# A change to a kernel

A Trainium2 kernel in raw Bass. Each change is traced through the code before it is run; then its result is given, and at the end why.

## The inputs

From the reference program:

~~~python
D_MODEL = 1024
BATCH = 1
SEQ = 1024
DEPTH = 1
DEC_BATCH = 8
DEC_SEQ = 4
PAST_LEN = 4096
PAGE_SIZE = 128
MIX_WIDTH = D_MODEL
NSA_WIDTH = MIX_WIDTH // 2
POOL_WIDTH = MIX_WIDTH - NSA_WIDTH
HEAD_DIM = 64
N_HEADS = NSA_WIDTH // HEAD_DIM
N_KV_HEADS = 2
GROUP = N_HEADS // N_KV_HEADS
ROPE_DIM = HEAD_DIM // 4
ROPE_THETA = 500000.0
CMP_BLOCK = 32
CMP_STRIDE = 16
CMP_HIDDEN = 256
SLC_BLOCK = 64
TOPK_BLOCKS = 16
WINDOW = 512
Q_BLOCK = 128
POOL_WINDOWS = (2, 4, 8, 16)
POOL_GROUP_WIDTH = POOL_WIDTH // len(POOL_WINDOWS)
POOL_STATE = max(POOL_WINDOWS) - 1
D_FF = 2816
RMS_EPS = 1e-6
FORCE_SCORE = 1e4
NEG_INF = -1e30
ATTN_SCALE = HEAD_DIM ** -0.5
KV_WIDTH = 2 * N_KV_HEADS * HEAD_DIM
OFF_KV_CMP = NSA_WIDTH
OFF_KV_SLC = OFF_KV_CMP + KV_WIDTH
OFF_KV_WIN = OFF_KV_SLC + KV_WIDTH
OFF_GATE = OFF_KV_WIN + KV_WIDTH
OFF_POOL = OFF_GATE + 3 * N_HEADS
IN_WIDTH = OFF_POOL + POOL_WIDTH
kernel_name = 'nsa_pool_macaron_hybrid_step'
~~~

The reference program's inputs, by name, type and shape:

~~~text
x_prompt: float32 [1, 1024, 1024]
x_sample: float32 [8, 4, 1024]
cache_kv_cmp: float32 [1, 320, 128, 2, 2, 64]
cache_kv_slc: float32 [1, 320, 128, 2, 2, 64]
page_table: int32 [8, 32]
state_kv_win: float32 [1, 8, 512, 2, 2, 64]
state_pool: float32 [1, 8, 15, 512]
n_ffn1: float32 [1, 1024]
w_ffn1_gate: float32 [1, 1024, 2816]
w_ffn1_up: float32 [1, 1024, 2816]
w_ffn1_down: float32 [1, 2816, 1024]
n_mix: float32 [1, 1024]
w_in: float32 [1, 1024, 1816]
w_cmp_k1: float32 [1, 2048, 256]
w_cmp_k2: float32 [1, 256, 64]
pe_cmp_k: float32 [1, 32, 64]
w_cmp_v1: float32 [1, 2048, 256]
w_cmp_v2: float32 [1, 256, 64]
pe_cmp_v: float32 [1, 32, 64]
w_pool: float32 [1, 4, 128, 128]
pool_scale: float32 [1, 512]
w_out: float32 [1, 1024, 1024]
n_ffn2: float32 [1, 1024]
w_ffn2_gate: float32 [1, 1024, 2816]
w_ffn2_up: float32 [1, 1024, 2816]
w_ffn2_down: float32 [1, 2816, 1024]
n_final: float32 [1024]
~~~

## The kernel

This version passes the check below. Parts that the changes do not touch are left out, as marked.

~~~python
from contextlib import ExitStack
import numpy as np
import concourse.bass as bass
from concourse import mybir
F32 = mybir.dt.float32
F32R = mybir.dt.float32r
I32 = mybir.dt.int32
ACT = mybir.ActivationFunctionType
ALU = mybir.AluOpType
AX = mybir.AxisListType
P = 128
BANK = 512
D_MODEL, SEQ, DEC_BATCH, DEC_SEQ = 1024, 1024, 8, 4
LOWS_AHEAD = 3
PAST_LEN, PAGE, WINDOW = 4096, 128, 512
N_SAMPLE = DEC_BATCH * DEC_SEQ
T = SEQ + N_SAMPLE
CHUNKS = 3
CH = T // CHUNKS
KT = D_MODEL // P
TT = SEQ // P + 1
D_FF = 2816
FT = D_FF // P
HD, N_HEADS, N_KV, GROUP = 64, 8, 2, 4
NSA_WIDTH, POOL_WIDTH, KV_WIDTH = 512, 512, 256
OFF_CMP, OFF_SLC, OFF_WIN, OFF_GATE = 512, 768, 1024, 1280
OFF_POOL = OFF_GATE + 3 * N_HEADS
IN_WIDTH = OFF_POOL + POOL_WIDTH
CMP_STRIDE, CMP_HIDDEN, CMP_BLOCK = 16, 256, 32
SLC_BLOCK = 64
POOL_WINDOWS = (2, 4, 8, 16)
POOL_STATE = 15
# ... lines 33 to 37 left out
        self.sem, self.n = sem, 0
# ... lines 39 to 44 left out
class Mem:
    def __init__(self, nc):
        self.nc, self.serial, self.stage_sems, self.ended_sems = nc, 0, [], []
    def sem(self, name):
        self.stage_sems.append(self.lasting_sem(name))
        return self.stage_sems[-1]
    def lasting_sem(self, name):
        self.serial += 1
        return self.nc.alloc_semaphore(name=f"{name}_{self.serial}")
# ... lines 54 to 62 left out
    def sb(self, stack, name, shape, dt=F32, side=None):
        self.serial += 1
        return stack.enter_context(self.nc.sbuf_tensor(f"{name}_{self.serial}", shape, dt, side=side))
    def ps(self, stack, name, shape=(P, BANK)):
        self.serial += 1
        return stack.enter_context(self.nc.psum_tensor(f"{name}_{self.serial}", list(shape), F32))
def product3(pe, out, w_hi, w_lo, x_hi, x_lo, first, last, onto=False):
# ... lines 70 to 74 left out
class LateNorm:
    def __init__(self, mem, scope, late_scope, K, name, side=None, lasting=False, folded=(), bare=False):
        self.K, self.folded = K, folded
        self.gain = mem.sb(scope, name + "_gain", [P, KT], side=side)
# ... lines 79 to 81 left out
        sem = mem.lasting_sem if lasting else mem.sem
        self.gain_in = sem(name + "_gain_in")
# ... lines 84 to 93 left out
    def load(self, sp, gain):
        sp.dma_start(self.gain[:], gain).then_inc(self.gain_in, 16)
    def square(self, act, xT, c):
        for k in range(0, KT, KT // 2):
            if c:
# ... lines 99 to 107 stand in the diff
        act.wait_ge(self.var_done, c + 1)
        act.activation(self.inv[:, chunk(c)], self.var_of(c), ACT.Sqrt).then_inc(self.root_done, 1)
    def folds(self, c):
# ... lines 111 to 133 left out
    def low(self, dve, xT, h_hi, h_lo, c, ks=range(KT)):
        dve.wait_ge(self.gain_in, 16)
        for k in ks:
            dve.wait_ge(self.hi_done, KT * c + k + 1)
            dve.scalar_tensor_tensor(h_lo[:, k, chunk(c)], xT[:, k, chunk(c)], self.gain[:, k:k + 1],
                                     h_hi[:, k, chunk(c)].bitcast(F32), ALU.mult, ALU.subtract).then_inc(self.lo_done, 1)
# ... lines 140 to 155 left out
class FinishRows:
    def __init__(self, mem, scope, K, xT, gain_row, y_prompt, y_sample):
        self.K, self.xT, self.gain_row, self.targets = K, xT, gain_row, (y_prompt, y_sample)
        self.gain = mem.sb(scope, "fin_gain", [P, D_MODEL])
# ... lines 160 to 162 left out
        self.gain_in, self.turned = mem.sem("fin_gain_in"), mem.sem("fin_turned")
# ... lines 164 to 177 left out
    def load(self, sp):
        sp.dma_start(self.gain[:], self.gain_row.to_broadcast([P, D_MODEL])).then_inc(self.gain_in, 16)
    def store(self, sp, t):
# ... lines 181 to 184 left out
        target = self.targets[0][t * P:t * P + n, :] if t < TT - 1 else self.targets[1]
        sp.dma_start(target, self.y[t][0:n, :]).then_inc(self.out_sem[t], 16)
    def wait_stored(self, sp):
        for sem in self.out_sem:
# ... lines 189 to 223 left out
    def invert_and_left(self, dve, t):
# ... lines 225 to 236 left out
        width = BANK if self.shared(t) else D_MODEL
        dve.scalar_tensor_tensor(y[0:n, 0:width], self.banks[t][0:n, 0:width], inv, self.gain[0:n, 0:width],
                                 ALU.mult, ALU.mult).then_inc(self.left_done, 1)
class TokenNorm:
    def __init__(self, mem, scope, early_scope, name, K, sums, inv):
        self.K, self.sums, self.inv = K, sums, inv
# ... lines 243 to 281 left out
    def take(self, act, i):
        first, last = 4 * P * i, min(4 * P * (i + 1), T)
        act.wait_ge(self.spread_done, min(4 * (i + 1), TT))
        act.activation(self.inv[:, first:last], self.banks[i][:, 0:last - first], ACT.Copy).then_inc(self.taken, 1)
def stage_ffn(nc, mem, K, xT, gain, w_gate, w_up, w_down, name, b_sum, copies=(), copied=None,
              ahead=None, finish=None, prepared=None):
    PAIRS = FT // 2
    KH = KT // 2
# ... lines 290 to 292 left out
    PLAIN_FORMS = (0, 4, 6, 7)
    PLACE_OF = {0: (0, 0), 4: (KH, 0), 5: (KH, 1), 6: (0, 1), 1: (0, 2), 3: (KH, 2)}
    HIGH_ORDER, LOW_ORDER = (1, 2, 3, 6), (2, 1, 3, 6)
    SUM_OF = {1: (0, 1), 2: (1, 2), 3: (0, 3), 5: (1, 4)}
# ... lines 297 to 301 left out
    wd_v = w_down.rearrange("(f p) n -> p f n", p=P)
    def order_of(q):
# ... lines 304 to 311 stand in the diff
        inv = norm.inv
        if finish:
            with ExitStack() as fin_scope:
                gain_row, y_prompt, y_sample, others_stored = finish
                fin = FinishRows(mem, fin_scope, K, xT, gain_row, y_prompt, y_sample)
        w_hi = mem.sb(scope, name + "_w_hi", [P, 4, KH, P], F32R)
# ... lines 318 to 325 left out
        with ExitStack() as landing:
            last_sum = mem.sb(landing, name + "_last_sum", [P, KH, CH])
        last_lo = mem.sb(scope, name + "_last_lo", [P, KH, CH], F32R)
        last_hi = mem.sb(scope, name + "_last_hi", [P, KH, CH], F32R)
        with ExitStack() as after:
            next_sq = mem.sb(after, name + "_next_sq", [P, KT, CH])
# ... lines 332 to 340 stand in the diff
            wd_raw = flat_w[:, 0:2 * D_MODEL].rearrange("p (s n) -> p s n", s=2)
            spare_temp = flat_w[:, 2 * D_MODEL:2 * D_MODEL + CH]
            wd_lo = wd_lo[:, 0:2 * D_MODEL].rearrange("p (s n) -> p s n", s=2)
        else:
            with ExitStack() as landing:
                wd_raw = mem.sb(landing, name + "_wd_raw", [P, 2, D_MODEL])[:]
            wd_lo = mem.sb(scope, name + "_wd_lo", [P, 2, D_MODEL], F32R)[:]
# ... lines 348 to 350 left out
        norm.tmp = above
        doubles = [mem.ps(scope, f"{name}_bank{i}", (P, 2 * BANK)) for i in range(4)]
        singles = [x[:, i * BANK:(i + 1) * BANK] for x in doubles for i in range(2)]
        bank_1, bank_6, bank_5, bank_7, bank_gate, bank_up = [x[:, 0:CH] for x in singles[2:8]]
        down_bank = [x[:, 0:CH] for x in singles[0:4]]
# ... lines 356 to 363 stand in the diff
                                                mem.sem(name + "_b_hi_done"), mem.sem(name + "_b_lo_done"))
        s_hi_done, s_lo_done = mem.sem(name + "_s_hi_done"), mem.sem(name + "_s_lo_done")
# ... lines 366 to 412 left out
        with nc.Block() as block:
            @block.gpsimd
            def _(pool):
                if copies:
                    pool.wait_ge(raw_landed[1][1], 32)
                for target, source in copies:
                    pool.dma_start(target, source).then_inc(copied, 16)
                if finish:
                    pool.wait_ge(fin.gain_in, 16)
# ... lines 422 to 425 left out
            def _(sp):
                def load_half(v, j, k, split):
                    if v:
                        sp.wait_ge(w_lo_done, 8 * v - 16 + split if v > 2 else 4 * v - 3 + 2 * j + k // KH)
                    sp.dma_start(gu_raw[:, j, k:k + KH], (wg_v, wu_v)[j][:, k:k + KH, v, :]).then_inc(
                        raw_landed[j][k // KH], 16)
                def load_raw(v):
                    load_half(v, 0, 0, 4)
                    load_half(v, 0, KH, 6)
                    load_half(v, 1, 0, 7)
                    load_half(v, 1, KH, 8)
                def load_down(q):
# ... lines 438 to 446 stand in the diff
                    if q + 1 < PAIRS:
                        load_raw(2 * q + 2)
                if finish:
                    sp.wait_ge(product_done, event(FT, 0))
                    fin.load(sp)
# ... lines 452 to 456 left out
                if ahead:
# ... lines 458 to 460 left out
                    sp.dma_start(next_load[0], next_load[1]).then_inc(next_landed, 16)
                    sp.wait_ge(next_norm.gain_in, 16)
            @block.scalar
            def _(act):
                def high_w(v, i):
# ... lines 466 to 468 left out
                    else:
                        act.wait_ge(raw_landed[RAW_OF[i][0]][RAW_OF[i][1] // KH], 16 * v + 16)
                    if n >= 4:
                        act.wait_ge(product_done, form_used(n - 4))
                    act.activation(w_hi[:, n % 4], form(i), ACT.Copy).then_inc(w_hi_done, 1)
                def scale(i, c, k0):
                    whole = operand(i)[0]
                    act.wait_ge(norm.gain_in, 16)
# ... lines 477 to 480 left out
                def high_b(i, count):
                    act.wait_ge(b_made, count)
                    whole, high, _ = operand(i)
                    act.activation(high, whole, ACT.Copy).then_inc(b_hi_done, 1)
                def high_s(k0):
                    for k in range(k0, k0 + KH):
                        act.activation(s_hi[:, k], xT[:, k, chunk(2)], ACT.Copy,
                                       scale=norm.gain[:, k:k + 1]).then_inc(s_hi_done, 1)
# ... lines 489 to 491 left out
                def high_a(g, c):
                    act.wait_ge(act_done[c], g + 1)
# ... lines 494 to 503 stand in the diff
                    token_norm.diagonals(act)
                high_s(0)
                high_s(KH)
                if prepared:
                    norm.square(act, xT, 2)
# ... lines 509 to 603 left out
            def _(dve):
                def sum_w(v, i):
                    gate_1, gate_2, up_1, up_2 = gu_raw[:, 0, 0:KH], gu_raw[:, 0, KH:KT], gu_raw[:, 1, 0:KH], gu_raw[:, 1, KH:KT]
                    at, count = SUM_OF[i]
# ... lines 608 to 629 left out
                def low_b(i):
                    whole, high, low = operand(i)
                    dve.wait_ge(b_hi_done, HIGH_ORDER.index(i) + 1)
                    dve.wait_ge(b_made, READ_BY[i])
                    dve.tensor_tensor(low, whole, high.bitcast(F32), ALU.subtract).then_inc(b_lo_done, 1)
# ... lines 635 to 642 left out
                def activate(g, c, up, ready, count):
                    dve.wait_ge(silu_scaled[c], g + 1)
                    dve.wait_ge(ready, count)
                    dve.tensor_tensor(gate_of[c], gate_of[c], up, ALU.mult).then_inc(act_done[c], 1)
# ... lines 647 to 661 left out
                def down_low(q):
                    dve.wait_ge(wd_hi_done, q + 1)
                    dve.tensor_tensor(wd_lo, wd_raw, wd_hi[:].bitcast(F32), ALU.subtract).then_inc(wd_split, 1)
                def first_tile():
# ... lines 666 to 674 stand in the diff
                    low_s(0)
                    low_s(KH)
                    if prepared:
# ... lines 678 to 691 left out
                    if prepared:
                        norm.invert(dve, 2)
                    activate(0, 1, bank_7, product_done, event(0, 4))
                    plain_gate(0, 2, bank_gate, 5)
# ... lines 696 to 701 stand in the diff
                    low_w(1, 7)
                    low_a(0, 2)
                def second_tile():
                    if not prepared:
# ... lines 706 to 838 left out
            def _(pe):
# ... lines 840 to 844 left out
                def strassen(g, i, which, out, opens):
                    if g == 2 and which in LOW_ORDER:
                        pe.wait_ge(b_lo_done, LOW_ORDER.index(which) + 1)
                    _, high, low = operand(which)
# ... lines 849 to 861 left out
                def first_tile():
                    for c in range(CHUNKS):
                        for j, bank in enumerate(((bank_1, bank_5, bank_gate)[c], (bank_6, bank_7, bank_up)[c])):
                            for k in range(KT):
# ... lines 866 to 872 left out
                                high, low = ((s_hi[:, k, :], s_lo[:, k, :]) if c == 2 else
# ... lines 874 to 883 left out
                def second_tile():
                    for slot in range(4):
                        j, half = slot // 2, slot % 2
                        pe.wait_ge(w_lo_done, 4 + slot + 1)
                        for c in (1, 0, 2):
# ... lines 889 to 891 left out
                            for part in range(KH):
                                k = KH * half + part
                                high, low = ((s_hi[:, k, :], s_lo[:, k, :]) if c == 2 else
# ... lines 895 to 989 left out
def stage_compress_prompt(nc, mem, K, packed, w1_first, w1_second, w2, bias, kc_out, vc_out, constants, narrow,
# ... lines 991 to 995 left out
    UNITS = KT // 2
    with ExitStack() as scope:
# ... lines 998 to 1005 left out
        rows = [mem.sb(scope, f"cp_rows{j}", [P, CMP_HIDDEN]) for j in range(2)]
# ... lines 1007 to 1014 left out
        turned, x_hi_done, x_ready = mem.sem("cp_turned"), mem.sem("cp_x_hi_done"), mem.sem("cp_x_ready")
# ... lines 1016 to 1020 left out
        with nc.Block() as block:
# ... lines 1022 to 1085 left out
            def _(pe):
# ... lines 1087 to 1133 left out
                for q in range(UNITS):
                    turn(0, q)
                pe.wait_ge(zeroed, 1)
                hidden_of(0, after_first)
                hidden_of(1, after_second)
# ... lines 1139 to 1145 stand in the diff
    SLOTS = CMP_BLOCK // CMP_STRIDE
# ... lines 1147 to 1152 stand in the diff
    TOTAL = NS * UNITS
    LAST = (NS - 1) * UNITS
    GELU_AFTER, SECOND_AFTER = AHEAD + 1, AHEAD + 2
# ... lines 1156 to 1158 left out
    turn_list, place = [], {}
# ... lines 1160 to 1174 left out
        place[x] = i
        taken_by_dve.append((taken_by_dve[-1] if i else 0) + (x[0] != "x" or x[2] == 0))
    with ExitStack() as scope:
        raw = trunk[:].rearrange("p k t -> p (k t)")[:, 0:2 * ROW].rearrange("p (h n) -> p h n", h=2)
        with ExitStack() as x_scope:
            x_in = [mem.sb(x_scope, f"cs_x_in{i}", [P, D_MODEL]) for i in range(XRING)]
        page_int = mem.sb(scope, "cs_page_int", [N_PAGES, NS], I32)
        page_float = mem.sb(scope, "cs_page_float", [N_PAGES, NS])
# ... lines 1183 to 1189 stand in the diff
        w1_lo = [mem.sb(scope, f"cs_w1_lo{j}", [P, 3, KT, CMP_HIDDEN], F32R) for j in range(2)]
        w2_sb = mem.sb(scope, "cs_w2", [P, 2, NF, HD])
        pe_sb = mem.sb(scope, "cs_pe", [P, 2, SLOTS * KT])
        x = [mem.sb(scope, f"cs_x{i}", [P, 3, WIDTH + 2]) for i in range(RING)]
        x_hi = [mem.sb(scope, f"cs_x_hi{i}", [P, 3, WIDTH + 2], F32R) for i in range(RING)]
        x_lo = [mem.sb(scope, f"cs_x_lo{i}", [P, 3, WIDTH + 2], F32R) for i in range(RING)]
# ... lines 1196 to 1203 stand in the diff
        index_landed, pages_ready = mem.sem("cs_index_landed"), mem.sem("cs_pages_ready")
        rows_done, rows_ready = mem.sem("cs_rows_done"), mem.sem("cs_rows_ready")
        w_landed = [mem.sem(f"cs_w_landed{j}") for j in range(2)]
        pe_landed, w2_landed = mem.sem("cs_pe_landed"), mem.sem("cs_w2_landed")
        raw_landed = [[mem.sem(f"cs_raw_landed{i}{h}") for h in range(2)] for i in range(2)]
        x_landed = [mem.sem(f"cs_x_landed{i}") for i in range(XRING)]
# ... lines 1210 to 1212 left out
        packed_done, turned, turn_taken = mem.sem("cs_packed_done"), mem.sem("cs_turned"), mem.sem("cs_turn_taken")
        x_half_taken, x_squared = mem.sem("cs_x_half_taken"), mem.sem("cs_x_squared")
        odd_done, x_hi_done = mem.sem("cs_odd_done"), mem.sem("cs_x_hi_done")
        diff_lo_done, odd_lo_done = mem.sem("cs_diff_lo_done"), mem.sem("cs_odd_lo_done")
# ... lines 1217 to 1223 stand in the diff
            return tile[:, m, 0:WIDTH].rearrange("p (g n) -> p g n", g=N_KV)
        mem.begin_stage()
        with nc.Block() as block:
            @block.sync
            def _(sp):
                def load_x(t):
                    if t < XRING:
                        sp.wait_ge(turned, place[("c", LAST + KT - 1)] + 1)
                    else:
                        sp.wait_ge(turned, place[("x", t - XRING, 1)] + 1)
                        sp.wait_ge(x_squared, t - XRING + 1)
                    if t < TT - 1:
                        sp.dma_start(x_in[t % XRING][:], x_prompt[t * P:(t + 1) * P, :]).then_inc(x_landed[t % XRING], 16)
                    else:
# ... lines 1238 to 1245 stand in the diff
                for j in range(2):
                    if j == 1:
                        for target, rows in constants:
                            sp.dma_start(target, rows).then_inc(constants_landed, 16)
                        for i in range(2):
                            sp.dma_start(pe_sb[:, i], pe_cols[i]).then_inc(pe_landed, 16)
                        for h in range(2):
                            sp.wait_ge(raw_landed[0][h], 16)
# ... lines 1254 to 1257 left out
                for b in range(NS - 2):
                    save(b)
# ... lines 1260 to 1268 stand in the diff
                    pool.tensor_tensor(whole[j][:, ODD, k0:k1], whole[j][:, 0, k0:k1], whole[j][:, 1, k0:k1],
                                       ALU.add).then_inc(w_summed, 1)
# ... lines 1271 to 1275 left out
                def gather(b, h):
                    if b:
                        pool.wait_ge(packed_done, 4 * b - 1 + h)
                    pool.indirect_dma_start(raw[:, h], None, source,
                                            bass.IndirectOffsetOnAxis(ap=rows_of[:, h, b:b + 1], axis=0)
                                            ).then_inc(raw_landed[b % 2][h], 16)
# ... lines 1282 to 1296 left out
            def _(act):
                def high_w1(j, k0, k1):
                    for m in range(3):
                        last = act.activation(w1_hi[j][:, m, k0:k1], whole[j][:, m, k0:k1], ACT.Copy)
                    last.then_inc(w_hi_done, 1)
                def pack(b, j, h):
                    act.wait_ge(raw_landed[b % 2][h], 16 * (b // 2 + 1))
# ... lines 1304 to 1310 stand in the diff
                    else:
                        act.wait_ge(mm_done, n // KT * (KT - 1) + n % KT + 1)
                def take_odd(n):
                    i, s = place[("c", n)], n % RING
                    act.wait_ge(turned, i + 1)
                    if n >= RING:
                        act.wait_ge(odd_lo_done, n - RING + 1)
                    act.activation(chunks_of(x[s], ODD), both(turn_bank[i % 2])[:, 1], ACT.Copy).then_inc(odd_done, 1)
                def high_x(n):
                    i, s = place[("c", n)], n % RING
                    act.wait_ge(turn_taken, taken_by_dve[i])
                    if n >= RING:
                        read(n - RING)
                    act.activation(x_hi[s][:], x[s][:], ACT.Copy).then_inc(x_hi_done, 1)
                def take_shared(b, j):
                    for f in range(NF):
# ... lines 1327 to 1329 left out
                        act.activation(shared[:, f], sum_bank[f][ODD][:, 0:WIDTH].rearrange("p (g n) -> p g n", g=N_KV),
                                       ACT.Copy).then_inc(shared_done, 1)
                def take_x_half(t):
                    i = place[("x", t, 1)]
                    rows = P if t < TT - 1 else N_SAMPLE
                    act.wait_ge(turned, i + 1)
                    act.activation(trunk[:, 4:8, t * P:t * P + rows],
                                   turn_bank[i % 2][:].rearrange("p (k n) -> p k n", k=4)[:, :, 0:rows],
                                   ACT.Copy).then_inc(x_half_taken, 1)
                def square_x(t):
                    rows = P if t < TT - 1 else N_SAMPLE
                    act.wait_ge(x_landed[t % XRING], 16 * (t // XRING + 1))
# ... lines 1342 to 1381 left out
            def _(dve):
# ... lines 1383 to 1387 left out
                def low_w1(j, k0, k1):
                    for m in range(3):
                        last = dve.tensor_tensor(w1_lo[j][:, m, k0:k1], whole[j][:, m, k0:k1],
                                                 w1_hi[j][:, m, k0:k1].bitcast(F32), ALU.subtract)
                    last.then_inc(w_split, 1)
                def take_chunks(n):
# ... lines 1394 to 1406 left out
                    dve.tensor_tensor(chunks_of(x[s], DIFF_ODD)[:, :, 0:PAIRS - 1], even[:, :, 1:PAIRS],
                                      odd[:, :, 0:PAIRS - 1], ALU.subtract).then_inc(turn_taken, 1)
# ... lines 1409 to 1413 left out
                def take_x(t):
                    i = place[("x", t, 0)]
                    rows = P if t < TT - 1 else N_SAMPLE
                    dve.wait_ge(turned, i + 1)
                    dve.tensor_copy(trunk[:, 0:4, t * P:t * P + rows],
                                    turn_bank[i % 2][:].rearrange("p (k n) -> p k n", k=4)[:, :, 0:rows]
                                    ).then_inc(turn_taken, 1)
                def add(b, j):
                    if 2 * b + j > 0:
                        dve.wait_ge(turned, place[("o", *divmod(2 * b + j - 1, 2))] + 1)
                    for f in range(NF):
# ... lines 1425 to 1432 left out
                        for m in (DIFF_EVEN, DIFF_ODD):
                            dve.wait_ge(sum_done, 3 * (NF * (2 * b + j) + f) + m + 2)
                            dve.tensor_tensor(hidden[:, f].rearrange("p g (n e) -> p e g n", e=2)[:, m],
                                              sum_bank[f][m][:, 0:WIDTH].rearrange("p (g n) -> p g n", g=N_KV),
                                              shared[:, f], ALU.add).then_inc(added, 1)
                def take_out(b, j):
                    i = place[("o", b, j)]
                    dve.wait_ge(turned, i + 1)
# ... lines 1441 to 1447 stand in the diff
                for h in range(2):
                    last = dve.tensor_scalar(rows_of[:, h], sum_bank[0][0][:, 0:NS], chunk_sb[:, h:h + 1], None, ALU.add)
                last.then_inc(rows_ready, 1)
                dve.wait_ge(constants_landed, 16 * len(constants))
                dve.tensor_scalar(pages[:], pages[:], 0, page_limit, ALU.max, ALU.min)
# ... lines 1453 to 1475 left out
            def _(pe):
                def room(i):
                    if i >= 2:
# ... lines 1479 to 1481 left out
                        else:
                            pe.wait_ge(turn_taken, taken_by_dve[i - 2])
                    return turn_bank[i % 2]
                def turn_chunks(n):
                    b, u = divmod(n, UNITS)
                    j, k = divmod(u, KT)
                    bank = room(place[("c", n)])
# ... lines 1489 to 1495 stand in the diff
                    tr.then_inc(turned, 1)
                def turn_x(t, half):
                    bank = room(place[("x", t, half)])
                    n = P if t < TT - 1 else N_SAMPLE
                    if half == 0:
                        pe.wait_ge(x_landed[t % XRING], 16 * (t // XRING + 1))
# ... lines 1502 to 1505 left out
                    tr.then_inc(turned, 1)
                def multiply(n):
                    b, u = divmod(n, UNITS)
                    j, k = divmod(u, KT)
                    s, first, last = n % RING, k == 0, k == KT - 1
# ... lines 1511 to 1515 left out
                    for f in range(NF):
                        for i, m in enumerate((ODD, DIFF_EVEN, DIFF_ODD)):
# ... lines 1518 to 1523 left out
                            width = WIDTH + 2 if b == 0 and m != ODD else WIDTH
# ... lines 1525 to 1561 left out
def stage_project(nc, mem, K, trunk, gain, w_in, z, z_sample, uT, outs, constants, state_pool, w_pool,
# ... lines 1563 to 1567 left out
    for first in range(0, OFF_POOL, QUARTER):
# ... lines 1569 to 1579 left out
    UNITS = [(i, m, c) for i in range(2) for m in range(2) for c in range(CHUNKS)]
    U = len(UNITS)
    UNITS += [(i, t, None) for i in range(2, len(GROUPS)) for t in range(TT)]
    at = {u: n for n, u in enumerate(UNITS)}
# ... lines 1584 to 1588 left out
    NS = DEC_BATCH * POOL_STATE
    maps_behind = {(2, 5): 0, (2, 8): 1, (3, 2): 2, (3, 6): 3}
    with ExitStack() as scope:
        norm.sq, norm.tmp = z[:, 0:KT, OFF_CMP:OFF_CMP + CH], z[:, 1, 864:864 + CH]
# ... lines 1593 to 1610 left out
        w_used, ahead, cmp_stored = mem.sem("in_w_used"), mem.sem("in_ahead"), mem.sem("in_cmp_stored")
# ... lines 1612 to 1617 left out
        landed, turned, rows_taken = mem.sem("pl_landed"), mem.sem("pl_turned"), mem.sem("pl_rows_taken")
# ... lines 1619 to 1627 left out
        with nc.Block() as block:
            @block.sync
            def _(sp):
                def load(i):
                    if i:
                        sp.wait_ge(w_split, KT * i)
                    at_column = 0
                    for start, n in GROUPS[i]:
                        sp.dma_start(w_raw[:, :, at_column:at_column + n],
                                     w_view[:, :, start:start + n]).then_inc(w_landed, 16)
                        at_column += n
# ... lines 1639 to 1657 left out
            def _(pool):
# ... lines 1659 to 1671 left out
                for n, (key, off) in enumerate((("cmp", OFF_CMP), ("slc", OFF_SLC), ("win", OFF_WIN))):
                    pool.wait_ge(rotated, n + 1)
                    pool.wait_ge(z_taken, TAKEN[group_with(off + KV_WIDTH - 1)])
                    first = 0 if key != "win" else (SEQ - WINDOW) // P
# ... lines 1676 to 1685 left out
            def _(act):
                def high(i):
                    n = WIDTHS[i]
                    if i == 0:
                        act.wait_ge(first_landed, 16)
                    else:
                        act.wait_ge(w_landed, LANDED[i])
                    for k in range(KT):
                        if i and k < KT - 1:
                            act.wait_ge(w_used, (KT - 1) * (i - 1) + k + 1)
                        elif i:
                            act.wait_ge(done, last_of[i - 1] + 1)
                        act.activation(w_hi[:, k, 0:n], w_raw[:, k, 0:n], ACT.Copy).then_inc(w_hi_done, 1)
# ... lines 1699 to 1740 left out
                def low(i):
                    n = WIDTHS[i]
                    for k in range(KT):
                        dve.wait_ge(w_hi_done, KT * i + k + 1)
                        dve.tensor_tensor(w_lo[:, k, 0:n], w_raw[:, k, 0:n], w_hi[:, k, 0:n].bitcast(F32),
                                          ALU.subtract).then_inc(w_split, 1)
# ... lines 1747 to 1923 left out
def stage_attend_prompt(nc, mem, K, z, kcp, vcp, mixT, saved_rows, loads_ahead, ahead, rows_out, copied,
# ... lines 1925 to 1934 left out
    RING = 2
# ... lines 1936 to 1960 left out
    at = {x: i for i, x in enumerate(order)}
# ... lines 1962 to 1993 left out
        turn_bank = [mem.ps(scope, f"at_turn_bank{i}") for i in range(2)]
        out_bank = [mem.ps(scope, f"at_out_bank{i}") for i in range(2)]
        kc_step, kc_ready = mem.sem("at_kc_step"), mem.sem("at_kc_ready")
        rows_saved, spread_landed = mem.sem("at_rows_saved"), mem.sem("at_spread_landed")
        dup_ready, turned, hi_done, split = (mem.sem("at_dup_ready"), mem.sem("at_turned"),
                                             mem.sem("at_hi_done"), mem.sem("at_split"))
# ... lines 2000 to 2073 left out
                def high(x):
                    i = at[x]
                    bank = turn_bank[i % 2]
                    act.wait_ge(turned, i + 1)
                    if x[0] == "k":
                        _, _, b, half = x
                        act.activation(kT_hi[:, b, half * BANK:(half + 1) * BANK], bank[:], ACT.Copy).then_inc(hi_done, 1)
                    elif x[0] == "q":
                        act.activation(q_split[:, x[1] % 2], bank[:].rearrange("p (r n) -> p r n", r=GROUP),
                                       ACT.Copy, scale=SCALE).then_inc(hi_done, 1)
                    elif x[0] == "v":
                        v, rows = products[x], rows_of(x)
                        if v >= RING:
                            act.wait_ge(pv_done, v - RING + 1)
                        act.activation(turned_hi[v % RING][0:rows, :], bank[0:rows, :], ACT.Copy).then_inc(hi_done, 1)
                    else:
                        if x[1]:
                            act.wait_ge(rows_saved, 16 * x[1])
                        act.activation(factor_rows[:], bank[0:ROWS, 0:P], ACT.Copy).then_inc(hi_done, 1)
# ... lines 2093 to 2138 left out
                def low(x):
                    i = at[x]
                    bank = turn_bank[i % 2]
                    dve.wait_ge(hi_done, i + 1)
                    if x[0] == "k":
                        _, _, b, half = x
                        out = (slice(None), b, slice(half * BANK, (half + 1) * BANK))
                        dve.tensor_tensor(kT_lo[out], bank[:], kT_hi[out].bitcast(F32), ALU.subtract).then_inc(split, 1)
                    elif x[0] == "q":
                        low_half = q_split[HD:2 * HD, x[1] % 2]
                        dve.scalar_tensor_tensor(
                            low_half, bank[HD:2 * HD, :].rearrange("p (r n) -> p r n", r=GROUP), SCALE,
                            low_half.bitcast(F32), ALU.mult, ALU.subtract).then_inc(split, 1)
                    elif x[0] == "v":
                        v, rows = products[x], rows_of(x)
                        dve.tensor_tensor(turned_lo[v % RING][0:rows, :], bank[0:rows, :],
                                          turned_hi[v % RING][0:rows, :].bitcast(F32), ALU.subtract).then_inc(split, 1)
                        if x in behind:
                            scale(*behind[x])
                    else:
                        dve.engine_nop().then_inc(split, 1)
# ... lines 2160 to 2347 left out
def stage_attend_sample(nc, mem, K, z_s, pages, cache_slc, state_win, kc, vc, gate, win_mask, ahead,
                        ahead_count, mixT, w_out, w_out_raw, w_out_landed, state_ahead, state_ahead_landed, vc_landed,
                        mask_landed):
    NP = PAST_LEN // PAGE
    HB = 2
    RQ = DEC_BATCH // HB
# ... lines 2354 to 2357 left out
    GP = BANK // P
    KG = NP // GP
    RING = 4
# ... lines 2361 to 2365 left out
    STEPS = ([("w", 0, None)] + [("p", 0, g) for g in range(5)] + [("w", 1, None)]
# ... lines 2367 to 2373 left out
    UNITS = [2 if kind == "w" else 1 for kind, _, _ in STEPS]
# ... lines 2375 to 2407 left out
        out_rows = [mem.sb(scope, f"as_out_rows{h}", [P, P]) for h in range(HB)]
# ... lines 2409 to 2819 left out
def stage_out_project(nc, mem, K, trunk, x_saved, w_out, w_raw_all, w_landed, mix_hi, mix_lo, norm, gain,
# ... lines 2821 to 2825 left out
    with ExitStack() as scope:
# ... lines 2827 to 2830 left out
        norm.sq = spare[:, 0:KT * CH].rearrange("p (k n) -> p k n", k=KT)
        norm.tmp = spare[:, KT * CH:(KT + 1) * CH]
# ... lines 2833 to 2839 left out
        with nc.Block() as block:
# ... lines 2841 to 2861 left out
            def _(act):
                def high(m):
                    act.wait_ge(w_landed[m % AHEAD], 16 * (m // AHEAD + 1))
                    act.activation(w_hi[m][:], w_raw[m % AHEAD], ACT.Copy).then_inc(w_hi_done, 1)
# ... lines 2866 to 2887 left out
            def _(dve):
                def low(m):
                    dve.wait_ge(w_hi_done, m + 1)
                    dve.tensor_tensor(w_lo[m][:], w_raw[m % AHEAD], w_hi[m][:].bitcast(F32),
                                      ALU.subtract).then_inc(w_split, 1)
# ... lines 2893 to 2955 left out
def stage_copy(nc, mem, pairs):
    copied = mem.sem("copied")
    with nc.Block() as block:
        @block.sync
        def _(sp):
            for target, source in pairs:
                sp.dma_start(target, source).then_inc(copied, 16)
            sp.wait_ge(copied, 16 * len(pairs))
def trunk_step(nc, x_prompt, x_sample, cache_cmp, cache_slc, page_table, state_win, state_pool,
# ... lines 2965 to 2971 left out
    kc_saved = nc.dram_tensor("kc_saved", [P, DEC_BATCH, PAST_LEN // CMP_STRIDE], F32).ap()
    vc_saved = nc.dram_tensor("vc_saved", [P, DEC_BATCH, 2, P], F32).ap()
# ... lines 2974 to 2980 left out
    with ExitStack() as whole:
        mem = Mem(nc)
        K = {"ident": mem.sb(whole, "ident", [P, P]), "ones": mem.sb(whole, "ones", [P, P])}
        pages = mem.sb(whole, "pages", [1, DEC_BATCH * n_pages], I32)
# ... lines 2985 to 2995 stand in the diff
                         state_win[0, b].rearrange("t c g d -> t (c g d)")[DEC_SEQ:WINDOW, :]) for b in range(DEC_BATCH)]
        state_copies.append((new_pool_sample[0, :, 0:POOL_STATE - DEC_SEQ, :], state_pool[0, :, DEC_SEQ:POOL_STATE, :]))
        states_copied = mem.lasting_sem("states_copied")
        projection = whole.enter_context(ExitStack())
        h_hi = mem.sb(projection, "in_h_hi", [P, KT, T], F32R, side="right")
        with ExitStack() as landing:
            f1_b_sum = mem.sb(landing, "f1_b_sum", [P, KT, T], side="right")
        h_lo = mem.sb(projection, "in_h_lo", [P, KT, T], F32R, side="right")
        in_norm = LateNorm(mem, projection, projection, K, "in", "right", True, (0,))
        with ExitStack() as landing:
            f1_wd_lo = mem.sb(landing, "f1_wd_lo", [P, KT * OFF_POOL // 4], F32R, side="right")
        in_w_raw = mem.sb(projection, "in_w_raw", [P, KT, OFF_POOL // 4], side="right")
        in_first_landed = mem.lasting_sem("in_first_landed")
# ... lines 3009 to 3016 stand in the diff
            with ExitStack() as scope_z:
                z = mem.sb(scope_z, "z", [P, TT, OFF_POOL])
                kcp = mem.sb(scope_z, "kcp", [P, SEQ // CMP_STRIDE])
                vcp = mem.sb(scope_z, "vcp", [P, P])
                for name, width in (("ident16", P), ("diagonal", P), ("edge", P), ("blocks", 120)):
                    K[name] = mem.sb(scope_z, name, [P, width], BF16)
                K["has_block"] = mem.sb(scope_z, "has_block", [P, 1])
                with ExitStack() as scope:
                    uT = mem.sb(scope, "uT", [P, 4, T])
                    packed = uT[:].rearrange("p k t -> p (k t)")[:, 0:CMP_STRIDE * KV_WIDTH].rearrange(
                        "p (j g s d) -> p j g s d", j=2, g=N_KV, s=CMP_STRIDE)
                    packed = [packed[:, j] for j in range(2)]
                    w1_ahead = trunk[:, 0:4, :].rearrange("p k t -> p (k t)")[:, 0:2 * KT * CMP_HIDDEN].rearrange(
                        "p (s k f) -> p s k f", s=CMP_BLOCK // CMP_STRIDE, k=KT)
                    with ExitStack() as inner:
                        for name, shape in (("cos", [P, TT, 8]), ("sin", [P, TT, 8]), ("inv_count", [P, 4, 16])):
                            K[name] = mem.sb(inner, name, shape)
                        constants = [(K["cos"][:], c_cos), (K["sin"][:], c_sin), (K["inv_count"][:], c_inv_count)]
# ... lines 3035 to 3052 left out
                gate = mem.sb(late, "gate", [P, 2, 3], side="right")
# ... lines 3054 to 3092 left out
            f2_landed = [[mem.lasting_sem(f"f2_{matrix}_landed{h}") for h in range(2)] for matrix in ("gate", "up")]
# ... lines 3094 to 3099 left out
        stage_ffn(nc, mem, K, trunk, n_ffn2, w2_gate[0], w2_up[0], w2_down[0], "f2", f2_b_sum,
                  prepared=(f2_h_hi, f2_h_lo, f2_norm, f2_gu_raw, f2_landed),
# ... lines 3102 to 3159 left out
        args.append(nc.dram_tensor(name, a.shape, mybir.dt.from_np(a.dtype), kind="ExternalInput").ap())
    for i, shape in enumerate(_OUTS):
# ... lines 3162 to 3165 left out
~~~

## The check

Each version is built for the chip and then run in the instruction-level simulator with its race detector on. The run must end, and the outputs must be finite and agree with the reference within bounds. A version can fail by a data race, a semaphore race, a deadlock, NaN or inf, wrong values, a read of memory that it has not written, or a refusal by the build. The simulator fills memory that was never written with NaN and refuses most reads of bytes that still belong to an earlier tile.

## Change 1, to the kernel above

~~~diff
--- before.py
+++ after.py
@@ -99,9 +99,9 @@
                 act.wait_ge(self.sum_done, 2 * c if c - 1 in self.folded else 2 * c - 1 + (k > 0))
             act.activation(self.sq[:, k:k + KT // 2], xT[:, k:k + KT // 2, chunk(c)],
                            ACT.Square).then_inc(self.sq_done, 1)
-    def high(self, act, xT, h_hi, c):
+    def high(self, act, xT, h_hi, c, ks=range(KT)):
         act.wait_ge(self.gain_in, 16)
-        for k in range(KT):
+        for k in ks:
             act.activation(h_hi[:, k, chunk(c)], xT[:, k, chunk(c)], ACT.Copy,
                            scale=self.gain[:, k:k + 1]).then_inc(self.hi_done, 1)
     def root(self, act, c):
@@ -304,8 +304,8 @@
         return (1, 0, 2) if q < PAIRS - 1 else (0, 1, 2)
     with ExitStack() as scope:
         if ahead:
-            h_hi, h_lo, next_norm, next_gain, next_w, wd_lo, next_load, next_landed, token_sums = ahead
-            norm = LateNorm(mem, scope, scope, K, name, bare=True)
+            h_hi, h_lo, next_norm, next_gain, next_w, wd_lo, next_load, next_landed, token_sums, first = ahead
+            norm, gu_raw, w_sum, first_landed, rows_saved = first
             norm.inv, norm.var = next_norm.inv, next_norm.var
         else:
             h_hi, h_lo, norm, gu_raw, first_landed = prepared
@@ -332,9 +332,8 @@
         s_hi = mem.sb(scope, name + "_s_hi", [P, KT, CH], F32R)
         s_lo = mem.sb(scope, name + "_s_lo", [P, KT, CH], F32R)
         wd_hi = mem.sb(scope, name + "_wd_hi", [P, 2, D_MODEL], F32R)
-        w_sum = mem.sb(scope, name + "_w_sum", [P, 2, KH, P])
-        if not prepared:
-            gu_raw = mem.sb(scope, name + "_gu_raw", [P, 2, KT, P])
+        if prepared:
+            w_sum = mem.sb(scope, name + "_w_sum", [P, 2, KH, P])
         spare_temp = None
         if ahead:
             flat_w = next_w[:].rearrange("p k n -> p (k n)")
@@ -356,8 +355,7 @@
         sum_bank = singles[0]
         if ahead:
             token_norm.banks = (singles[0], singles[1], singles[0])
-        raw_landed = first_landed if prepared else [[mem.sem(f"{name}_{matrix}_landed{h}") for h in range(2)]
-                                                    for matrix in ("gate", "up")]
+        raw_landed = first_landed
         w_summed, w_hi_done, w_lo_done = (mem.sem(name + "_w_summed"), mem.sem(name + "_w_hi_done"),
                                           mem.sem(name + "_w_lo_done"))
         scaled, b_made, b_hi_done, b_lo_done = (mem.sem(name + "_scaled"), mem.sem(name + "_b_made"),
@@ -438,9 +436,6 @@
                     if q:
                         sp.wait_ge(down_done, DOWNS * q)
                     sp.dma_start(wd_raw, wd_v[:, 2 * q:2 * q + 2, :]).then_inc(wd_landed, 16)
-                if not prepared:
-                    norm.load(sp, gain)
-                    load_raw(0)
                 for q in range(PAIRS):
                     load_down(q)
                     load_raw(2 * q + 1)
@@ -494,10 +489,10 @@
                     if g >= 2:
                         act.wait_ge(down_done, DOWNS * (g // 2))
                     act.activation(a_hi[:, g % 2, chunk(c)], gate_of[c], ACT.Copy).then_inc(a_hi_done[c], 1)
-                if not prepared:
-                    norm.high(act, xT, h_hi, 0)
-                for i in PLAIN_FORMS:
+                for n, i in enumerate(PLAIN_FORMS):
                     high_w(0, i)
+                    if not prepared and n < 2:
+                        norm.high(act, xT, h_hi, 0, range(KH * n, KH * n + KH))
                 if not prepared:
                     token_norm.root(act)
                     norm.high(act, xT, h_hi, 1)
@@ -666,9 +661,10 @@
                     dve.wait_ge(norm.gain_in, 16)
                     if not prepared:
                         token_norm.mean_square(dve)
-                        norm.low(dve, xT, h_hi, h_lo, 0)
-                    for i in PLAIN_FORMS:
+                    for n, i in enumerate(PLAIN_FORMS):
                         low_w(0, i)
+                        if not prepared and n < 2:
+                            norm.low(dve, xT, h_hi, h_lo, 0, range(KH * n, KH * n + KH))
                     if not prepared:
                         token_norm.invert(dve)
                         norm.low(dve, xT, h_hi, h_lo, 1)
@@ -696,6 +692,8 @@
                     low_a(0, 1)
                     low_w(1, 0)
                     low_w(1, 4)
+                    if not prepared:
+                        dve.wait_ge(rows_saved, 32 * (DEC_BATCH // 2))
                     rescale(0, 2)
                     activate(0, 2, bank_up, product_done, event(0, 6))
                     low_w(1, 6)
@@ -1139,7 +1137,8 @@
                 flip(1)
                 second(1)
 def stage_compress_sample(nc, mem, K, page_rows, spread, chunk_of, source, w1, w2, pe_cols, bias, kc_saved, vc_saved,
-                          constants, trunk, x_prompt, x_sample, pages, page_limit, token_sums):
+                          constants, trunk, x_prompt, x_sample, pages, page_limit, token_sums,
+                          last_packed, out_rows, last_saved, next_loads):
     NS, N_CHUNKS = DEC_BATCH, PAST_LEN // CMP_STRIDE
     PAIRS = N_CHUNKS // 2
     WIDTH = N_KV * PAIRS
@@ -1147,6 +1146,7 @@
     NF = CMP_HIDDEN // P
     UNITS = 2 * KT
     RING, AHEAD, XRING = 3, 2, 4
+    OUT = PAST_LEN // CMP_STRIDE + 2 * P
     ROW = CMP_STRIDE * KV_WIDTH
     N_PAGES = PAST_LEN // PAGE
     DIFF_EVEN, DIFF_ODD, ODD = 0, 1, 2
@@ -1183,7 +1183,7 @@
         spread_sb = mem.sb(scope, "cs_spread", [N_PAGES, P])
         chunk_sb = mem.sb(scope, "cs_chunk", [P, 2])
         rows_of = mem.sb(scope, "cs_rows_of", [P, 2, NS], I32)
-        packed = [mem.sb(scope, f"cs_packed{i}", [P, N_KV, CMP_STRIDE, HD]) for i in range(4)]
+        packed = [mem.sb(scope, f"cs_packed{i}", [P, N_KV, CMP_STRIDE, HD])[:] for i in range(3)] + [last_packed]
         w1_hi = [mem.sb(scope, f"cs_w1_hi{j}", [P, 3, KT, CMP_HIDDEN], F32R) for j in range(2)]
         with ExitStack() as landing:
             whole = [mem.sb(landing, f"cs_w1_whole{j}", [P, 3, KT, CMP_HIDDEN]) for j in range(2)]
@@ -1196,8 +1196,8 @@
         shared = mem.sb(scope, "cs_shared", [P, NF, N_KV, PAIRS])
         hidden = mem.sb(scope, "cs_hidden", [P, NF, N_KV, N_CHUNKS])
         squares = mem.sb(scope, "cs_squares", [P, D_MODEL])
-        kc_out = [mem.sb(scope, f"cs_kc{i}", [P, N_CHUNKS]) for i in range(2)]
-        vc_out = [mem.sb(scope, f"cs_vc{i}", [P, 2 * P]) for i in range(2)]
+        kc_out, vc_out = [[out_rows[:, at + i * OUT:at + i * OUT + width] for i in range(2)]
+                          for at, width in ((0, N_CHUNKS), (N_CHUNKS, 2 * P))]
         turn_bank = [mem.ps(scope, f"cs_turn{i}") for i in range(2)]
         sum_bank = [[mem.ps(scope, f"cs_sum{f}{m}") for m in range(3)] for f in range(NF)]
         constants_landed = mem.sem("cs_constants_landed")
@@ -1217,7 +1217,7 @@
         mm_done, sum_done = mem.sem("cs_mm_done"), mem.sem("cs_sum_done")
         shared_done = mem.sem("cs_shared_done")
         added, gelu_done = mem.sem("cs_added"), mem.sem("cs_gelu_done")
-        saved = [mem.sem(f"cs_saved{i}") for i in range(2)]
+        saved = [mem.sem("cs_saved"), last_saved]
         def both(bank):
             return bank[:].rearrange("p (g e n) -> p e g n", e=2, g=N_KV)
         def chunks_of(tile, m):
@@ -1238,8 +1238,8 @@
                         sp.dma_start(x_in[t % XRING][0:N_SAMPLE, :], x_sample).then_inc(x_landed[t % XRING], 16)
                 def save(b):
                     sp.wait_ge(turn_taken, taken_by_dve[place[("o", b, 1)]])
-                    sp.dma_start(kc_saved[:, b, :], kc_out[b % 2][:]).then_inc(saved[b % 2], 16)
-                    sp.dma_start(vc_saved[:, b].rearrange("p t n -> p (t n)"), vc_out[b % 2][:]).then_inc(saved[b % 2], 16)
+                    sp.dma_start(kc_saved[:, b, :], kc_out[b % 2]).then_inc(saved[b % 2], 16)
+                    sp.dma_start(vc_saved[:, b].rearrange("p t n -> p (t n)"), vc_out[b % 2]).then_inc(saved[b % 2], 16)
                 sp.dma_start(page_int[:], page_rows).then_inc(index_landed, 16)
                 sp.dma_start(spread_sb[:], spread).then_inc(index_landed, 16)
                 sp.dma_start(chunk_sb[:], chunk_of).then_inc(index_landed, 16)
@@ -1260,9 +1260,11 @@
                 save(NS - 2)
                 for t in range(TT):
                     load_x(t)
+                sp.wait_ge(turned, place[("c", LAST + UNITS - 1)] + 1)
+                for target, rows, landed in next_loads:
+                    sp.dma_start(target, rows).then_inc(landed, 16)
                 save(NS - 1)
-                for i in range(2):
-                    sp.wait_ge(saved[i], 32 * (NS // 2))
+                sp.wait_ge(saved[0], 32 * (NS // 2))
             @block.gpsimd
             def _(pool):
                 def sum_w1(j, k0, k1):
@@ -1304,7 +1306,7 @@
                     if b:
                         act.wait_ge(turned, place[("c", UNITS * (b - 1) + KT * j + KT - 1)] + 1)
                     rows = raw[:, h].rearrange("p (s j g d) -> p j g s d", s=CMP_STRIDE, j=2, g=N_KV)
-                    act.activation(packed[2 * j + h][:], rows[:, j], ACT.Copy).then_inc(packed_done, 1)
+                    act.activation(packed[2 * j + h], rows[:, j], ACT.Copy).then_inc(packed_done, 1)
                 def read(n):
                     if n % KT == KT - 1:
                         act.wait_ge(sum_done, 3 * NF * (n // KT + 1))
@@ -1441,7 +1443,7 @@
                     if b >= 2:
                         dve.wait_ge(saved[b % 2], 32 * (b // 2))
                     out = kc_out[b % 2] if j == 0 else vc_out[b % 2]
-                    dve.tensor_copy(out[:], turn_bank[i % 2][:, 0:N_CHUNKS]).then_inc(turn_taken, 1)
+                    dve.tensor_copy(out, turn_bank[i % 2][:, 0:N_CHUNKS]).then_inc(turn_taken, 1)
                 dve.wait_ge(index_landed, 48)
                 dve.tensor_copy(page_float[:], page_int[:]).then_inc(pages_ready, 1)
                 dve.wait_ge(rows_done, 1)
@@ -1489,7 +1491,7 @@
                     if k == 0:
                         pe.wait_ge(packed_done, 4 * b + 2 * j + 2)
                     for h in range(2):
-                        rows = packed[2 * j + h][:].rearrange("p g (k s) d -> p g k (s d)", s=2)
+                        rows = packed[2 * j + h].rearrange("p g (k s) d -> p g k (s d)", s=2)
                         for g in range(N_KV):
                             at = (2 * g + h) * PAIRS
                             tr = pe.transpose(bank[:, at:at + PAIRS], rows[:, g, k, :], K["ident"][:])
@@ -2985,11 +2987,24 @@
         cmp_bias = mem.sb(whole, "cmp_bias", [P, 2 * CMP_HIDDEN // P])
         trunk = mem.sb(whole, "trunk", [P, KT, T])
         token_sums = mem.sb(whole, "token_sums", [P, TT])
+        first = whole.enter_context(ExitStack())
+        f1_norm = LateNorm(mem, first, first, K, "f1", lasting=True, bare=True)
+        f1_gu_raw = mem.sb(first, "f1_gu_raw", [P, 2, KT, P])
+        f1_w_sum = mem.sb(first, "f1_w_sum", [P, 2, KT // 2, P])
+        f1_landed = [[mem.lasting_sem(f"f1_{matrix}_landed{h}") for h in range(2)] for matrix in ("gate", "up")]
+        rows_saved = mem.lasting_sem("cs_last_saved")
+        f1_loads = [(f1_norm.gain[:], n_ffn1, f1_norm.gain_in)]
+        f1_loads += [(f1_gu_raw[:, j, 4 * h:4 * h + 4],
+                      w[0].rearrange("(k p) (f n) -> p k f n", p=P, n=P)[:, 4 * h:4 * h + 4, 0, :], f1_landed[j][h])
+                     for j, w in enumerate((w1_gate, w1_up)) for h in range(2)]
         stage_compress_sample(nc, mem, K, page_columns, c_spread, c_chunk_of,
                               cache_cmp[0].rearrange("a (c s) k g d -> (a c) (s k g d)", s=CMP_STRIDE), *cmp_weights, cmp_bias, kc_saved, vc_saved,
                               [(K["ident"][:], c_ident), (K["ones"][:], c_ones), (pages[:], page_table)],
                               trunk, x_prompt[0], x_sample.rearrange("b t n -> (b t) n"), pages,
-                              cache_slc.shape[1] - 1, token_sums)
+                              cache_slc.shape[1] - 1, token_sums,
+                              f1_gu_raw[:].rearrange("p j k n -> p (j k n)").rearrange(
+                                  "p (g s d) -> p g s d", g=N_KV, s=CMP_STRIDE),
+                              f1_w_sum[:].rearrange("p i k n -> p (i k n)"), rows_saved, f1_loads)
         mem.end_stage()
         win_rows = WINDOW - DEC_SEQ
         state_copies = [(new_win_sample[0, b].rearrange("t c g d -> t (c g d)")[0:win_rows, :],
@@ -3009,8 +3024,10 @@
         first_w = (in_w_raw[:, :, 0:POOL_WIDTH // 2],
                    w_in[0].rearrange("(k p) n -> p k n", p=P)[:, :, OFF_POOL:OFF_POOL + POOL_WIDTH // 2])
         stage_ffn(nc, mem, K, trunk, n_ffn1, w1_gate[0], w1_up[0], w1_down[0], "f1", f1_b_sum,
-                  state_copies, states_copied, (h_hi, h_lo, in_norm, n_mix, in_w_raw, f1_wd_lo, first_w, in_first_landed, token_sums))
+                  state_copies, states_copied, (h_hi, h_lo, in_norm, n_mix, in_w_raw, f1_wd_lo, first_w, in_first_landed, token_sums,
+                   (f1_norm, f1_gu_raw, f1_w_sum, f1_landed, rows_saved)))
         mem.end_stage()
+        first.close()
         ahead, rows_copied = mem.lasting_sem("loaded_ahead"), mem.lasting_sem("rows_copied")
         with ExitStack() as mixer, ExitStack() as late:
             z_sample = mem.sb(mixer, "z_sample", [P, OFF_POOL])
~~~

### Trace

1. Hunks in order.
 - `LateNorm.high` takes `ks`.
 - `stage_ffn` with `ahead` takes `norm, gu_raw, w_sum, first_landed, rows_saved` from outside.
 - `w_sum` is allocated inside only if `prepared`; `gu_raw` never is.
 - `raw_landed = first_landed`, and the sp loads of gain and tile 0 are removed.
 - ACT and DVE interleave `norm.high`/`norm.low` for chunk 0 with the plain forms.
 - DVE gains a wait on `rows_saved`.
 - `stage_compress_sample` takes `last_packed`, `out_rows`, `last_saved`, `next_loads`; `packed[3]`, `kc_out` and `vc_out` become views; SP issues the next loads and no longer waits on `saved[1]`.
 - `trunk_step` allocates the `first` group, builds `f1_loads`, passes them, and closes `first` after the FFN.

2. View shapes. `f1_gu_raw` is [P, 2, 8, 128], 2048 floats. `last_packed` is g=2, s=16, d=64, also 2048. The ACT write `packed[2 * j + h]` takes `rows[:, j]` with dims p g s d, which matches. The PE view "p g (k s) d -> p g k (s d)" gives k=8 and 128 columns, contiguous inside each g. `f1_w_sum` is 2·4·128 = 1024 floats. OUT = 256 + 256 = 512, so kc is at 0:256 and 512:768, vc at 256:512 and 768:1024. The four are disjoint and end at 1024. The comprehension's outer loop yields (kc pair, vc pair), matching the unpacking. All are fp32 in SBUF with partitions in dim 0.

3. Does the prefetch overwrite `packed[3]` while it is live? Its last writer is ACT `pack(7, 1, 1)`. PE waits `packed_done >= 4 * b + 2 * j + 2` = 32 at b=7, j=1, k=0, then transposes units 120 to 127. LAST = 7·16 = 112, so LAST + UNITS - 1 = 127, the final chunk unit. SP waits `turned >= place[("c", 127)] + 1`, incremented by that unit's last transpose. By the Trainium skill's TensorE page, matmuls complete in program order, so all earlier reads are done. The WAR is closed by that wait.

4. Can this wait block something SP still owes? All nine `load_x` precede it, so any x transposes placed before c 127 have their data. After it comes `save(7)`, which waits on o(7,1), a product that itself needs unit 127. `save(6)` is earlier. Nothing in the compress stage waits for the prefetched tensors. No cycle.

5. Semaphore values. `last_saved` gets 32 from each of saves 1, 3, 5, 7: 128 in all. `take_out` waits for 32, 64, 96 at b = 3, 5, 7, and save(b) is issued only after that take, so no later DMA can fill an earlier count. FFN waits 32·(8//2) = 128, the full value. `saved[0]` reaches 128 from saves 0, 2, 4, 6 and SP waits for it before the stage ends. `f1_landed[j][h]` gets 16 each; tile 1 adds 16 only after `w_lo_done` reached 1 to 4, so the first waits cannot be filled by it. `gain_in` gets 16 once, since `norm.load` is gone.

6. Can a DMA in flight over the stage boundary hit a cleared semaphore or freed memory? `next_loads` uses `f1_norm.gain_in` (built with `lasting=True`) and `lasting_sem` ones, and the last save uses `rows_saved`, also lasting. Sources and targets lie in `first`, open until after FFN. The DRAM rows `kc_saved[:, 7]` are covered too: DVE observes 128 before FFN ends, and the attention comes later.

7. Who first writes `w_sum` in FFN? Visible `sum_w` is a DVE function combining raw halves; its calls are left out. Tiles 0 and 1 use PLAIN_FORMS only. The loads of tile 2 wait for `4 * v - 3 + 2 * j + k // KH` = 5, 6, 7, 8. Any sum needs at least two halves, so `w_lo_done` >= 6, which is `low_w(1, 4)`, the line directly before the new `dve.wait_ge(rows_saved, ...)`. Thus a sum of tile 2 on DVE falls after the wait. ACT reads the sums only as forms afterwards. Whether a left-out line borrows `w_sum` as scratch is not visible.

8. ACT order now: high_w(0,0), high k 0-3, high_w(0,4), high k 4-7, high_w(0,6), high_w(0,7). `hi_done` still counts k+1. The slots are n = 0..3, below the `n >= 4` wait. DVE: low_w(0,0) needs `w_hi_done`, low k 0-3 needs `hi_done` 1..4, low_w(0,4), low k 4-7 needs 5..8. Each wait is for an ACT instruction at the same place in its sequence; no circular wait. The ranges are 0..3 and 4..7, covering KT.

9. Did PE rely on the old DVE order, where `w_lo_done >= 1` implied all of `h_lo` chunk 0? Its waits for c=0 are in left-out lines 866 to 872. The room there suits separate waits on `lo_done` and `w_lo_done`, but the text is not shown. This remains a risk, not a finding.

10. Loads. The old `load_raw(0)` used `(wg_v, wu_v)[j][:, k:k + KH, 0, :]`. The new view "(k p) (f n) -> p k f n" with [:, 4h:4h+4, 0, :] targets `gu_raw[:, j, 4h:4h+4]`, KH = 4, the same blocks. The gain goes to `f1_norm.gain[:]` from `n_ffn1`, as `load` did. `norm.inv` and `norm.var` are still assigned before use.

11. Overlays. `x_in` (16384 bytes) lies over page_int, page_float, spread, chunk, rows_of (648 bytes) and then `packed[0]` and most of `packed[1]`; it starts after unit LAST + KT - 1, the last j=0 unit. `packed[3]` lay beyond it, so moving it changes nothing there. `whole`/`w1_lo` remain paired after `w1_hi`. In FFN `next_sq` still sits exactly on `s_hi` (11264 bytes), ahead of the removed tensors.

12. Space in the compress stage: ident+ones 1024, pages 1024, bias 16, trunk 33792, sums 36, `first` 12288+32, small tiles 648, packed 24576, w1 hi and lo 98304, w2 1024, pe 128, nine x tiles of 3096 = 27864, shared 2048, hidden 4096, squares 4096. The sum is 210996, against about 208 KiB usable (224 - 16 KiB). Before it was 32 less, since 8192 + 4096 moved one for one. It fits unless `bare` hides a large tensor, which its overwritten `inv` and `var` speak against. FFN's total stays level.

13. Does `first.close()` break stack order? FFN's own scope is already closed, and `projection` sits on the right side, so `first` is the top of the left side. The stage is over, so no engine still uses it. The permanent semaphores grow by the norm's set plus five; their total cannot be formed here.

14. Weighing: no visible fault. The riskiest new access is the prefetch into `f1_gu_raw` over `packed[3]`, closed by `sp.wait_ge(turned, place[("c", LAST + UNITS - 1)] + 1)`; next is `w_sum` against the last save, closed by the `rows_saved` wait. Left over are the hidden PE waits, hidden uses of `w_sum`, and the semaphore count. The forecast is a pass.

Verdict before the run: it passes the check (chance of passing: 83 in 100).

### Result

The version passed the check.

## Why change 1 passed

A near version failed with a data race:

~~~text
RaceCondition: Single-core race (core 0)
WRITE(cs_x_in2_27) without proper synchronization with prior op READ(cs_packed2_35) which is PE instruction #2690, but this WRITE is only synchronized with PE instructions through #2671. The current op is SDMA packets on HWDGE queue of SP (qSPDynamicHW) engines 0,1,2,3,4,5,6,7,8,9,10,11,12,13,14,15 (#28 on engine 0).
Prior Instruction I-5959 :  PE Matmult wait:S[cs_packed_done_88]>=32 out=[dt.float32@cs_turn0_57_set:[[512, 128], [1, 128]]] in=[dt.float32@ident_1_set:[[128, 128], [1, 128]], dt.float32@cs_packed2_35_set:[[2048, 128], [1, 128]]] start_tensor_calc=True stop_tensor_calc=True is_transpose=True tile_size=(128, 128) tile_position=(0, 0) 
[cut]
~~~

From that version to this one:

~~~diff
--- before.py
+++ after.py
@@ -1139,5 +1139,5 @@
 def stage_compress_sample(nc, mem, K, page_rows, spread, chunk_of, source, w1, w2, pe_cols, bias, kc_saved, vc_saved,
                           constants, trunk, x_prompt, x_sample, pages, page_limit, token_sums,
-                          first_packed, out_rows, last_saved, next_loads):
+                          last_packed, out_rows, last_saved, next_loads):
     NS, N_CHUNKS = DEC_BATCH, PAST_LEN // CMP_STRIDE
     PAIRS = N_CHUNKS // 2
@@ -1184,5 +1184,5 @@
         chunk_sb = mem.sb(scope, "cs_chunk", [P, 2])
         rows_of = mem.sb(scope, "cs_rows_of", [P, 2, NS], I32)
-        packed = [first_packed] + [mem.sb(scope, f"cs_packed{i}", [P, N_KV, CMP_STRIDE, HD])[:] for i in range(1, 4)]
+        packed = [mem.sb(scope, f"cs_packed{i}", [P, N_KV, CMP_STRIDE, HD])[:] for i in range(3)] + [last_packed]
         w1_hi = [mem.sb(scope, f"cs_w1_hi{j}", [P, 3, KT, CMP_HIDDEN], F32R) for j in range(2)]
         with ExitStack() as landing:
@@ -1261,8 +1261,7 @@
                 for t in range(TT):
                     load_x(t)
-                    if t == XRING - 1:
-                        sp.wait_ge(turned, place[("c", LAST + KT - 1)] + 1)
-                        for target, rows, landed in next_loads:
-                            sp.dma_start(target, rows).then_inc(landed, 16)
+                sp.wait_ge(turned, place[("c", LAST + UNITS - 1)] + 1)
+                for target, rows, landed in next_loads:
+                    sp.dma_start(target, rows).then_inc(landed, 16)
                 save(NS - 1)
                 sp.wait_ge(saved[0], 32 * (NS // 2))
~~~

The weakest place is the overlay of `x_in` on the tiles allocated after `x_scope` closes. Its four tiles take 16384 bytes. The small tiles take 648 and each `packed` tile 8192, so the first two `packed` tiles kept in the stage's scope end at about 8840 and 17032. `load_x(t)` for `t < XRING` waits only for `place[("c", LAST + KT - 1)] + 1`, the last j = 0 unit.

This version's `for i in range(3)] + [last_packed]` puts `packed[0]` and `packed[1]` there. They are read as `packed[2 * j + h]` with j = 0, so the wait covers their last reads.

The near version made `packed[0]` the external view, which slid `packed[1]` and `packed[2]` under `x_in`. `x_in2`, bytes 8192 to 12288, then covered the start of `packed[2]`, a j = 1 tile read until unit 127. The message names that pair: WRITE `cs_x_in2_27` against READ `cs_packed2_35`, by a transpose carrying `wait:S[cs_packed_done_88]>=32`. That is 4·7 + 2·1 + 2, so b = 7, j = 1.

The external tile is now `packed[3]`, also j = 1, so its prefetch must wait for `place[("c", LAST + UNITS - 1)] + 1`; that line does so. The earlier wait with this layout was not run. The deciding rule, that a DMA's write must be synchronized with PE's last read of shared bytes, comes from the message; the layout comes from the code.

The trace in hindsight. The forecast was right. Steps 3 and 11 decided it. Step 3 closes the prefetch over `packed[3]` with the wait for unit 127. Step 11 places `x_in` on `packed[0]` and most of `packed[1]`, the exact spot where the near version failed, though it leaves unsaid that the j = 1 tiles must stay clear. Step 14 does not rank this overlay among the risks.

The counts hold: 128 on `rows_saved`, 5 to 8 for tile 2's loads, 210996 bytes.

Step 9 rests on left-out PE waits, step 7 on unseen uses of `w_sum`, step 12 on the hidden tiles of a `bare` norm, and step 13 on an unformed semaphore total. The pass settles these doubts for the checker; for a chip it does not settle those of steps 9 and 7.

To carry over. When one tile of a list moves out of a scope whose start is overlaid by another buffer, recompute in bytes which tiles slide under that buffer, and check that its first write waits for the last read of each.
